# Winograd FFN input for the first token half: high and low activation parts stored as pairs and fed to one 512-column matmul, with SBUF slots redistributed

A Trainium2 kernel in Tile, reviewed for correctness before it was run.

## The reference

~~~python
import math
import jax, jax.numpy as jnp
from jax import lax
import numpy as np
D_MODEL = 1024
BATCH = 1
SEQ = 1024
DEPTH = 1
DEC_BATCH = 8
DEC_SEQ = 8
PAST_LEN = 8192
PAGE_SIZE = 128
D_FF = 2816
POOL_WINDOWS = (2, 4, 8, 16)
N_POOL_GROUPS = 4
POOL_WIDTH = D_MODEL
POOL_GROUP = POOL_WIDTH // N_POOL_GROUPS
POOL_HIST = 16 - 1
SSD_EXPAND = 2
D_INNER = SSD_EXPAND * D_MODEL
SSD_HEAD_DIM = 64
N_SSD_HEADS = D_INNER // SSD_HEAD_DIM
N_SSD_GROUPS = 4
HEADS_PER_GROUP = N_SSD_HEADS // N_SSD_GROUPS
D_STATE = 128
CONV_WIDTH = 4
BC_DIM = N_SSD_GROUPS * D_STATE
CONV_DIM = D_INNER + 2 * BC_DIM
CHUNK = 128
N_BRANCHES = 2
IN_PROJ_DIM = POOL_WIDTH + D_INNER + CONV_DIM + N_SSD_HEADS + N_BRANCHES * D_MODEL
EPS = 1e-6
kernel_name = 'hybrid_pool_ssd_macaron_step'
def rmsnorm(x, g):
    xf = x.astype(jnp.float32)
    y = xf * lax.rsqrt(jnp.mean(xf * xf, axis=-1, keepdims=True) + EPS)
    return (y * g.astype(jnp.float32)).astype(x.dtype)
def swiglu(x, w_in, w_out):
    gu = x @ w_in
    g, u = gu[..., :D_FF], gu[..., D_FF:]
    return (jax.nn.silu(g) * u) @ w_out
def pool_mix(u_ext, T, out_pos0, w_group, scale):
    Bsz = u_ext.shape[0]
    f32 = jnp.float32
    uf = u_ext.astype(f32)
    cs = jnp.concatenate([jnp.zeros((Bsz, 1, POOL_WIDTH), f32), jnp.cumsum(uf, axis=1)], axis=1)
    pos = out_pos0 + jnp.arange(T)
    means = []
    for gi, w in enumerate(POOL_WINDOWS):
        c0, c1 = gi * POOL_GROUP, (gi + 1) * POOL_GROUP
        s = cs[:, POOL_HIST + 1:, c0:c1] - cs[:, POOL_HIST + 1 - w:POOL_HIST + 1 - w + T, c0:c1]
        cnt = jnp.minimum(pos + 1, w).astype(f32)
        means.append(s / cnt[None, :, None])
    d = jnp.concatenate(means, axis=-1) - uf[:, POOL_HIST:]
    d = d.astype(u_ext.dtype).reshape(Bsz, T, N_POOL_GROUPS, POOL_GROUP)
    y = jnp.einsum('btgc,gcd->btgd', d, w_group).reshape(Bsz, T, POOL_WIDTH)
    return y * scale
def causal_conv(xbc, hist, w, b):
    T = xbc.shape[1]
    xp = jnp.concatenate([hist, xbc], axis=1)
    y = b + xp[:, 0:T] * w[0]
    for k in range(1, CONV_WIDTH):
        y = y + xp[:, k:k + T] * w[k]
    return jax.nn.silu(y), xp[:, -(CONV_WIDTH - 1):]
def ssd_scan(x, dt, A, bm, cm, h0):
    f32 = jnp.float32
    Bsz, T = x.shape[0], x.shape[1]
    L = min(CHUNK, T)
    pad = (-T) % L
    if pad:
        padf = lambda a: jnp.pad(a, [(0, 0), (0, pad)] + [(0, 0)] * (a.ndim - 2))
        x, dt, bm, cm = padf(x), padf(dt), padf(bm), padf(cm)
    Tp = T + pad
    nc = Tp // L
    G, R, P, N = N_SSD_GROUPS, HEADS_PER_GROUP, SSD_HEAD_DIM, D_STATE
    xr = x.astype(f32).reshape(Bsz, nc, L, G, R, P)
    dtr = dt.astype(f32).reshape(Bsz, nc, L, G, R)
    br = bm.astype(f32).reshape(Bsz, nc, L, G, N)
    cr = cm.astype(f32).reshape(Bsz, nc, L, G, N)
    a_cs = jnp.cumsum(dtr * A.reshape(G, R), axis=2)
    xdt = xr * dtr[..., None]
    acs_t = jnp.moveaxis(a_cs, 2, -1)
    causal = jnp.tril(jnp.ones((L, L), dtype=bool))
    seg = jnp.where(causal, acs_t[..., :, None] - acs_t[..., None, :], -jnp.inf)
    decay = jnp.exp(seg)
    cb = jnp.einsum('bclgn,bcsgn->bcgls', cr, br)
    y_diag = jnp.einsum('bcgrls,bcsgrp->bclgrp', cb[:, :, :, None] * decay, xdt)
    decay_end = jnp.exp(a_cs[:, :, -1:] - a_cs)
    st = jnp.einsum('bclgn,bclgr,bclgrp->bcgrpn', br, decay_end, xdt)
    chunk_decay = jnp.exp(a_cs[:, :, -1])
    def step(h, inp):
        s_c, d_c = inp
        return h * d_c[..., None, None] + s_c, h
    h_last, h_prev = lax.scan(step, h0.astype(f32).reshape(Bsz, G, R, P, N),
                              (jnp.moveaxis(st, 1, 0), jnp.moveaxis(chunk_decay, 1, 0)))
    h_prev = jnp.moveaxis(h_prev, 0, 1)
    y_off = jnp.einsum('bclgn,bcgrpn,bclgr->bclgrp', cr, h_prev, jnp.exp(a_cs))
    y = (y_diag + y_off).reshape(Bsz, Tp, N_SSD_HEADS, P)[:, :T]
    return y, h_last.reshape(Bsz, N_SSD_HEADS, P, N)
def token_mixing(hn, pool_hist, out_pos0, conv_hist, ssm_h0, w_in, pool_w_group, pool_scale,
                 pool_w_out, conv_w, conv_b, dt_bias, a_log, d_skip, ssd_norm, ssd_w_out, w_o):
    f32 = jnp.float32
    Bsz, T, _ = hn.shape
    proj = hn @ w_in
    s1 = POOL_WIDTH
    s2 = s1 + D_INNER
    s3 = s2 + CONV_DIM
    s4 = s3 + N_SSD_HEADS
    u, z, xbc, dt_raw, gate_logits = (proj[..., :s1], proj[..., s1:s2], proj[..., s2:s3],
                                      proj[..., s3:s4], proj[..., s4:])
    u_ext = jnp.concatenate([pool_hist.astype(u.dtype), u], axis=1)
    branch_pool = pool_mix(u_ext, T, out_pos0, pool_w_group, pool_scale) @ pool_w_out
    new_pool = u_ext[:, -POOL_HIST:]
    xbc_c, new_conv = causal_conv(xbc, conv_hist.astype(xbc.dtype), conv_w, conv_b)
    xs = xbc_c[..., :D_INNER].reshape(Bsz, T, N_SSD_HEADS, SSD_HEAD_DIM)
    bm = xbc_c[..., D_INNER:D_INNER + BC_DIM].reshape(Bsz, T, N_SSD_GROUPS, D_STATE)
    cm = xbc_c[..., D_INNER + BC_DIM:].reshape(Bsz, T, N_SSD_GROUPS, D_STATE)
    dt = jax.nn.softplus(dt_raw.astype(f32) + dt_bias.astype(f32))
    A = -jnp.exp(a_log.astype(f32))
    y, new_ssm = ssd_scan(xs, dt, A, bm, cm, ssm_h0)
    y = y + d_skip.astype(f32)[:, None] * xs.astype(f32)
    yg = (y.reshape(Bsz, T, D_INNER) * jax.nn.silu(z.astype(f32)))
    yg = yg.reshape(Bsz, T, N_SSD_GROUPS, D_INNER // N_SSD_GROUPS)
    yg = yg * lax.rsqrt(jnp.mean(yg * yg, axis=-1, keepdims=True) + EPS)
    y = (yg.reshape(Bsz, T, D_INNER) * ssd_norm.astype(f32)).astype(hn.dtype)
    branch_ssd = y @ ssd_w_out
    gates = jax.nn.sigmoid(gate_logits.astype(f32)).reshape(Bsz, T, N_BRANCHES, D_MODEL)
    merged = (gates[:, :, 0] * branch_pool.astype(f32) + gates[:, :, 1] * branch_ssd.astype(f32)).astype(hn.dtype)
    return merged @ w_o, new_pool, new_conv, new_ssm
def setup_inputs(seed: int = 0) -> dict:
    key = jax.random.key(seed)
    ks = iter(jax.random.split(key, 32))
    nrm = lambda shape, scale: scale * jax.random.normal(next(ks), shape, jnp.float32)
    gain = lambda shape: 1.0 + nrm(shape, 0.05)
    Lr = DEPTH
    x_prompt = nrm((BATCH, SEQ, D_MODEL), 1.0)
    x_sample = nrm((DEC_BATCH, DEC_SEQ, D_MODEL), 1.0)
    state_pool = nrm((Lr, DEC_BATCH, POOL_HIST, POOL_WIDTH), 1.0)
    state_conv = nrm((Lr, DEC_BATCH, CONV_WIDTH - 1, CONV_DIM), 1.0)
    state_ssm = nrm((Lr, DEC_BATCH, N_SSD_HEADS, SSD_HEAD_DIM, D_STATE), 0.5)
    norm_ffn1 = gain((Lr, D_MODEL))
    ffn1_w_in = nrm((Lr, D_MODEL, 2 * D_FF), D_MODEL ** -0.5)
    ffn1_w_out = nrm((Lr, D_FF, D_MODEL), D_FF ** -0.5)
    norm_mix = gain((Lr, D_MODEL))
    w_in = nrm((Lr, D_MODEL, IN_PROJ_DIM), D_MODEL ** -0.5)
    pool_w_group = nrm((Lr, N_POOL_GROUPS, POOL_GROUP, POOL_GROUP), POOL_GROUP ** -0.5)
    pool_scale = gain((Lr, POOL_WIDTH))
    pool_w_out = nrm((Lr, POOL_WIDTH, D_MODEL), POOL_WIDTH ** -0.5)
    conv_w = nrm((Lr, CONV_WIDTH, CONV_DIM), CONV_WIDTH ** -0.5)
    conv_b = nrm((Lr, CONV_DIM), 0.02)
    dt0 = jnp.exp(jax.random.uniform(next(ks), (Lr, N_SSD_HEADS), jnp.float32,
                                     minval=math.log(1e-3), maxval=math.log(1e-1)))
    dt_bias = dt0 + jnp.log(-jnp.expm1(-dt0))
    a_log = jnp.log(jax.random.uniform(next(ks), (Lr, N_SSD_HEADS), jnp.float32, minval=1.0, maxval=16.0))
    d_skip = gain((Lr, N_SSD_HEADS))
    ssd_norm = gain((Lr, D_INNER))
    ssd_w_out = nrm((Lr, D_INNER, D_MODEL), D_INNER ** -0.5)
    w_o = nrm((Lr, D_MODEL, D_MODEL), D_MODEL ** -0.5)
    norm_ffn2 = gain((Lr, D_MODEL))
    ffn2_w_in = nrm((Lr, D_MODEL, 2 * D_FF), D_MODEL ** -0.5)
    ffn2_w_out = nrm((Lr, D_FF, D_MODEL), D_FF ** -0.5)
    norm_final = gain((D_MODEL,))
    return {'x_prompt': x_prompt, 'x_sample': x_sample, 'state_pool': state_pool,
            'state_conv': state_conv, 'state_ssm': state_ssm, 'norm_ffn1': norm_ffn1,
            'ffn1_w_in': ffn1_w_in, 'ffn1_w_out': ffn1_w_out, 'norm_mix': norm_mix, 'w_in': w_in,
            'pool_w_group': pool_w_group, 'pool_scale': pool_scale, 'pool_w_out': pool_w_out,
            'conv_w': conv_w, 'conv_b': conv_b, 'dt_bias': dt_bias, 'a_log': a_log,
            'd_skip': d_skip, 'ssd_norm': ssd_norm, 'ssd_w_out': ssd_w_out, 'w_o': w_o,
            'norm_ffn2': norm_ffn2, 'ffn2_w_in': ffn2_w_in, 'ffn2_w_out': ffn2_w_out,
            'norm_final': norm_final}
def reference(x_prompt, x_sample, state_pool, state_conv, state_ssm, norm_ffn1, ffn1_w_in,
              ffn1_w_out, norm_mix, w_in, pool_w_group, pool_scale, pool_w_out, conv_w, conv_b,
              dt_bias, a_log, d_skip, ssd_norm, ssd_w_out, w_o, norm_ffn2, ffn2_w_in,
              ffn2_w_out, norm_final):
    def layer(x, pool_hist, out_pos0, conv_hist, h0, l):
        x = x + 0.5 * swiglu(rmsnorm(x, norm_ffn1[l]), ffn1_w_in[l], ffn1_w_out[l])
        mix, new_pool, new_conv, new_ssm = token_mixing(
            rmsnorm(x, norm_mix[l]), pool_hist, out_pos0, conv_hist, h0, w_in[l], pool_w_group[l],
            pool_scale[l], pool_w_out[l], conv_w[l], conv_b[l], dt_bias[l], a_log[l], d_skip[l],
            ssd_norm[l], ssd_w_out[l], w_o[l])
        x = x + mix
        x = x + 0.5 * swiglu(rmsnorm(x, norm_ffn2[l]), ffn2_w_in[l], ffn2_w_out[l])
        return x, new_pool, new_conv, new_ssm
    xp, xs = x_prompt, x_sample
    pp, cp, sp, ps, cs, ss = [], [], [], [], [], []
    for l in range(DEPTH):
        xp, a, b, c = layer(xp, jnp.zeros((BATCH, POOL_HIST, POOL_WIDTH), xp.dtype), 0,
                            jnp.zeros((BATCH, CONV_WIDTH - 1, CONV_DIM), xp.dtype),
                            jnp.zeros((BATCH, N_SSD_HEADS, SSD_HEAD_DIM, D_STATE), jnp.float32), l)
        pp.append(a); cp.append(b); sp.append(c)
        xs, d, e, f = layer(xs, state_pool[l], PAST_LEN, state_conv[l], state_ssm[l], l)
        ps.append(d); cs.append(e); ss.append(f)
    y_prompt = rmsnorm(xp, norm_final)
    y_sample = rmsnorm(xs, norm_final)
    return (y_prompt, y_sample, jnp.stack(pp), jnp.stack(cp), jnp.stack(sp),
            jnp.stack(ps), jnp.stack(cs), jnp.stack(ss))
_drawn_inputs = setup_inputs
def setup_inputs(seed=0):
    import zlib
    import numpy as np
    out = dict(_drawn_inputs(seed))
    spreads = {}
    factors = {'pool_scale': 2.941, 'd_skip': 22.967, 'norm_ffn2': 3.301, 'ssd_norm': 2.734}
    for name, (base, spread) in spreads.items():
        noise = np.random.default_rng([zlib.crc32(name.encode()), seed]).standard_normal(out[name].shape)
        drawn = base * np.exp(spread * noise) if base else spread * noise
        out[name] = __import__('jax').numpy.asarray(drawn.astype(out[name].dtype))
    for name, factor in factors.items():
        out[name] = (out[name] * factor).astype(out[name].dtype)
    return out
~~~

## The kernel before

This version passed the check below.

Parts that the change does not touch are left out, as marked.

~~~python
from contextlib import ExitStack
import concourse.bass as bass
import concourse.tile as tile
from concourse import mybir
from concourse.masks import make_identity
from concourse._compat import with_exitstack
F32 = mybir.dt.float32
F32R = mybir.dt.float32r
I32 = mybir.dt.int32
AF = mybir.ActivationFunctionType
ALU = mybir.AluOpType
P = 128
D = 1024
KD = D // P
FF = 2816
NFF = FF // P
SEQ = 1024
NB, NT = 8, 8
NS = NB * NT
EPS = 1e-6
HIST = 15
CH = 128
NH, NG, HPG, HD, DS = 32, 4, 8, 64, 128
CONVD = 3072
OFF_U, OFF_Z, OFF_X, OFF_B, OFF_C = 0, 1024, 3072, 5120, 5632
OFF_DT, OFF_G0, OFF_G1 = 6144, 6176, 7200
HALVES = (0, 1)
NTOK = (512, 576)
PIECES = (((0, 512),), ((0, 288), (288, 576)), ((0, 256),), ((256, 576),))
HALF_OF = (0, 1, 1, 1)
NPAIR = (256, 288)
N_ACT, N_BIG, N_PD = 58, 3, 4
N_RAW, N_W = 6, 3
N_FX, N_S, N_PDF = 17, 4, 6
N_PLAIN, N_APART = (3, 2), 1
PRODUCTS = (("1", 0), ("2", 1), ("6", 0), ("5", 2), ("7", 0), ("3", 2), ("4", 0))
STEP = (6.5, 4.8)
SSD0 = (2.0, 2.0)
CONV_D = (1.0, 3.0)
STEP_S = 2.5
GP = (0.7, 1.2)
PACE = 2.0
HN_AT, HN_PACE = 25.0, 2.0
MP = 2.0
R_WAIT0 = 2.0
R_WAIT = 0.5
F_Y = 0.5
X1_AT = 4.0
T_AT, T_PACE = 2.0, 1.5
TURN_AT, CONST_AT = 60.0, 40.0
HP, HP_ST = 40, 0
PART_AT, PART_W, PART_PACE = 20.0, 4.0, 3.0
N_PRE = 3
# ... lines 54 to 63 left out
):
    nc = tc.nc
    V, S, T, G = nc.vector, nc.scalar, nc.tensor, nc.gpsimd
    dma = nc.sync.dma_start
    cp = ctx.enter_context(tc.tile_pool(name="const", bufs=1))
    sp = ctx.enter_context(tc.tile_pool(name="work", bufs=2))
    dp = ctx.enter_context(tc.tile_pool(name="dram", bufs=1, space=bass.MemoryType.DRAM))
    uid = [0]
    def nm(s):
        uid[0] += 1
        return f"{s}_{uid[0]}"
    def act(shape=(P, 576), dt=F32, name="a"):
        return sp.tile(list(shape), dt, tag="act", bufs=N_ACT, name=nm(name))
    stage = {}
    def open_stage(name, npd):
        st = ExitStack()
        stage["p"] = st.enter_context(tc.tile_pool(name=name, bufs=2))
        stage["ps"] = st.enter_context(tc.tile_pool(name=name + "_psum", bufs=8, space=bass.MemoryType.PSUM))
        stage["npd"], stage["name"] = npd, name
        return st
    def big(dt=F32, name="b"):
        return stage["p"].tile([P, 4, 576], dt, tag="big", bufs=N_BIG, name=nm(name))
    def small(shape, name="s", bufs=2, dt=F32, pool=None):
        return (pool or stage["p"]).tile(list(shape), dt, tag=name, bufs=bufs, name=nm(name))
    def fx(dt=F32, name="x"):
        if stage["name"] == "mix":
            return act((P, 576), dt, name)
        return stage["p"].tile([P, 576], dt, tag="fx", bufs=N_FX, name=nm(name))
    def psum(tag="ps", name="ps"):
        npd = stage["npd"]
        return stage["ps"].tile([P, 512], F32, tag=tag, bufs=npd if tag == "pd" else 8 - npd, name=nm(name))
    pe = [0.0]
    chains = []
    class Chain:
        def __init__(self, gen, delay):
            self.gen, self.due, self.done = gen, pe[0] + delay, False
        def step(self):
            try:
                self.due = pe[0] + (next(self.gen) or 0.0)
            except StopIteration:
                self.done = True
                chains.remove(self)
    def start(gen, delay=0.0):
        c = Chain(gen, delay)
        chains.append(c)
        return c
# ... lines 110 to 118 left out
    def finish(c):
        while not c.done:
            c.step()
    def tick():
        while chains:
            c = min(chains, key=lambda q: q.due)
            if c.due > pe[0]:
                return
            c.step()
    def mm(out, lhsT, rhs, start=True, stop=True, free=False):
        T.matmul(out, lhsT, rhs, start=start, stop=stop, skip_group_check=free)
        pe[0] += max(out.free_size(), 64) / 2400.0 * (1 if rhs.dtype == F32R else 4)
    def tr(out, in_, idn):
        T.transpose(out, in_, idn)
        pe[0] += 0.107
    def const(shape, src, name):
        t = cp.tile(list(shape), F32, tag=name, name=name)
        nc.scalar.dma_start(t, src)
        return t
    ident = cp.tile([P, P], F32, tag="ident", name="ident")
    make_identity(nc, ident)
    ones = cp.tile([P, P], F32, tag="ones", name="ones")
    G.memset(ones, 1.0)
    mhalf = cp.tile([P, 8], F32, tag="mhalf", name="mhalf")
# ... lines 143 to 158 left out
    cols = cp.tile([P, nr], F32, tag="cols", name="cols")
# ... lines 160 to 170 left out
    cwh = cp.tile([P, 5, 24], F32, tag="cwh", name="cwh")
    tri = cp.tile([P, P], F32, tag="tri", name="tri")
    strict = cp.tile([P, P], F32, tag="strict", name="strict")
    tri_s = cp.tile([NS, NS], F32, tag="tri_s", name="tri_s")
    strict_s = cp.tile([NS, NS], F32, tag="strict_s", name="strict_s")
    bsel = cp.tile([NS, NB], F32, tag="bsel", name="bsel")
    bsel3 = cp.tile([96, 4], F32, tag="bsel3", name="bsel3")
    invcnt = cp.tile([P, 16], F32, tag="invcnt", name="invcnt")
    dtb = cp.tile([NH, 1], F32, tag="dtb", name="dtb")
    Abc = cp.tile([P, NH], F32, tag="Abc", name="Abc")
    Dcol = cp.tile([P, 16], F32, tag="Dcol", name="Dcol")
    hp = [0]
    late = []
    def load_consts():
# ... lines 185 to 191 left out
        dsk = d_skip[0].rearrange("(q h) -> h q", h=2)
        for hh in range(2):
            hold(Dcol[hh * HD :], late[1][hh * HD : hh * HD + 1, 0, :1])
            dma(Dcol[hh * HD : (hh + 1) * HD, :], dsk[hh].partition_broadcast(HD))
        for i in range(3):
            hold(bsel3[i * 32 :], late[1][i * 32 : i * 32 + 1, 0, :1])
# ... lines 198 to 204 left out
    xspill = [[dp.tile([P, NTOK[h]], F32, tag=f"xs{h}_{m}", name=f"xspill{h}_{m}") for m in range(KD)] for h in HALVES]
    accd = [[dp.tile([P, NTOK[h]], F32, tag=f"ac{h}_{m}", name=f"accd{h}_{m}") for m in range(KD)] for h in HALVES]
    acs_d = [dp.tile([4, NH, CH], F32, tag=f"acsd{h}", name=f"acsd{h}") for h in HALVES]
    acs_sd = dp.tile([NH, NS], F32, tag="acssd", name="acssd")
    cd_sd = dp.tile([NH, NB], F32, tag="cdsd", name="cdsd")
    dtd_sd = dp.tile([NS, NH], F32, tag="dtdsd", name="dtdsd")
# ... lines 211 to 213 left out
    def load_w(w, k0, nk, c0, ncol=P, behind=None, keep=False):
        if (k0, c0) in ahead:
            return ahead.pop((k0, c0))
        if (w.tensor.name, k0, c0) in parted:
            nth[0] += 1
            out = []
            for t, src in zip(("wh", "wl"), parted[w.tensor.name, k0, c0]):
                if nth[0] % 2:
                    o = sp.tile([P, 4 * P], F32, tag="wraw", bufs=N_RAW, name=nm(t)).bitcast(F32R)
                else:
                    o = sp.tile([P, 4 * P], F32R, tag=t, bufs=N_W, name=nm(t))
                o = o[:, : nk * P]
                dma(o.bitcast(F32), src)
                out.append(o.rearrange("p (k c) -> p k c", c=ncol))
            return tuple(out)
        raw, wh, wl = (sp.tile([P, 4 * P], d, tag=t, bufs=n, name=nm(t))[:, : nk * ncol]
                       for t, d, n in (("wraw", F32, N_RAW), ("wh", F32R, N_W), ("wl", F32R, N_W)))
        if behind is not None:
            hold(raw, behind)
        dma(raw.rearrange("p (k c) -> p k c", c=ncol),
            w[k0 * P : (k0 + nk) * P, c0 : c0 + ncol].rearrange("(k p) c -> p k c", p=P))
        with tc.high_priority(hp[0]):
            S.activation(wh, raw, AF.Copy)
            V.tensor_tensor(wl, raw, wh.bitcast(F32), op=ALU.subtract)
        if keep:
            to = [dp.tile([P, nk * P], F32, tag=nm("part"), name=nm("part")) for _ in range(2)]
            for a, b in zip(to, (wh, wl)):
                dma(a, b.bitcast(F32))
            parted[w.tensor.name, k0, c0] = to
        return wh.rearrange("p (k c) -> p k c", c=ncol), wl.rearrange("p (k c) -> p k c", c=ncol)
    parted, nth = {}, [0]
    def part(w, chunks):
        for k0, nk, c0 in chunks:
            t = fx(name="pr")[:, : nk * P]
            dma(t.rearrange("p (k c) -> p k c", c=P),
                w[k0 * P : (k0 + nk) * P, c0 : c0 + P].rearrange("(k p) c -> p k c", p=P))
            yield PART_W
            a = fx(F32R, "ph")[:, : nk * P]
            split(t, a, t.bitcast(F32R))
            to = [dp.tile([P, nk * P], F32, tag=nm("part"), name=nm("part")) for _ in range(2)]
# ... lines 254 to 257 left out
    def products(out, Wh, Wl, kk, cs, xs, k, nk):
        for ps_, (W, lo_) in enumerate(((Wh, False), (Wh, True), (Wl, False))):
            for (h, fh, fl), pts in zip(xs, out):
                X = (fl if lo_ else fh)[k]
                for pt, (a, b) in zip(pts, PIECES[h]):
                    mm(pt[:, : b - a], W[:, kk, cs], X[:, a:b],
                       start=(k == 0 and ps_ == 0), stop=(k == nk - 1 and ps_ == 2))
    def banks(xs, tag, name):
        return [[psum(tag, name) for _ in PIECES[x[0]]] for x in xs]
    def dense(w, rk0, nk, c0, xs, tag="pd", name="pd", keep=False):
        out = banks(xs, tag, name)
        for kb in range(0, nk, 4):
            n4 = min(4, nk - kb)
            wh, wl = load_w(w, rk0 + kb, n4, c0, keep=keep and xs[0][0] == 0)
            for kk in range(n4):
                products(out, wh, wl, kk, slice(0, P), xs, kb + kk, nk)
                tick()
        return out
    def dense2(w, rk0, c0, xs, tags=("pd", "pd"), name="pd"):
        wh, wl = load_w(w, rk0, 2, c0, 2 * P)
        for j in range(2):
            out = banks(xs, tags[j], name)
            for k in range(2):
                products(out, wh, wl, k, slice(j * P, (j + 1) * P), xs, k, 2)
            yield out
            tick()
    def split(src, hi, lo, scale=1.0):
        S.activation(hi, src, AF.Identity, scale=scale)
        if isinstance(scale, float) and scale == 1.0:
            V.tensor_tensor(lo, src, hi.bitcast(F32), op=ALU.subtract)
        else:
            V.scalar_tensor_tensor(lo, src, scale, hi.bitcast(F32), op0=ALU.mult, op1=ALU.subtract)
    def rsqrt(r, ss):
        G.tensor_tensor(r, ss, mhalf[: ss.shape[0], : ss.shape[1]], op=ALU.pow)
    def along(out, r, i, n=P):
        mm(out, r[:n, i : i + 1].broadcast_to([n, P]), ident[:n, :n])
    def rstd(tiles, h, count, out, pace=1.0):
        N = NTOK[h]
        nch = 4 + h
        s = act((P, N), name="ssq")
        for i, x in enumerate(tiles):
# ... lines 299 to 304 left out
            if i % 2:
                yield pace
        yield max(pace, 1.5)
        pt = psum("ps", "pss")
        for c in range(nch):
            n = P if c < 4 else NS
            mm(pt[:n, c : c + 1], s[:, c * P : c * P + n], ones[:, 0:1])
        sm = small((P, 3, 5), "rsm", 2, pool=sp)
        v = sm[:, 2, :nch]
        if h == 1:
# ... lines 315 to 322 left out
        for c in range(4):
            along(pr[:, c * P : (c + 1) * P], sm[:, 0], c)
        S.copy(r[:, :512], pr)
        if h == 1:
            along(pt[:, 64:128], sm[:, 0], 4, NS)
            S.copy(r[:, 512:], pt[:, 64:128])
        yield R_WAIT
        out.append(r)
        yield 1.5
    def norm_split(xt, h, gi, out, pace=1.0):
        N = NTOK[h]
        rr = []
        yield from rstd(xt, h, D, rr, pace)
        hi, lo = [], []
        for k in range(KD):
            a = act((P, N), F32R, "hi")
            b = act((P, N), F32R, "lo")
            t = act((P, N), name="xn")
            V.tensor_tensor(t, xt[k], rr[0], op=ALU.mult)
            split(t, a, b, cols[:, gi + k : gi + k + 1])
            hi.append(a)
            lo.append(b)
            yield pace
        out.append((h, hi, lo))
    def scaled(out, pts, h, r):
        for pt, (a, b) in zip(pts, PIECES[h]):
            V.tensor_tensor(out[:, a:b], pt[:, : b - a], r[:, a:b], op=ALU.mult)
    def func(out, pts, h, f, scale=1.0):
        for pt, (a, b) in zip(pts, PIECES[h]):
            S.activation(out[:, a:b], pt[:, : b - a], f, scale=scale)
    def wino_weights(w, ka, kb, nk, ca, cb, raws=None):
        if raws is None:
            raws = wino_raw(w, ka, kb, nk, ca, cb)
        a11, a12, a21, a22 = raws
        def add(a, b, op, name):
            t = stage["p"].tile([P, 4 * P], F32, tag="wsum", bufs=N_S, name=nm(name))[:, : nk * P]
            with tc.high_priority(hp[0]):
                G.tensor_tensor(t, a, b, op=op)
            return t
        def parts(a):
            wh, wl = (sp.tile([P, 4 * P], F32R, tag=t, bufs=N_W, name=nm(t))[:, : nk * P] for t in ("wh", "wl"))
            with tc.high_priority(hp[0]):
                S.activation(wh, a, AF.Copy)
                V.tensor_tensor(wl, a, wh.bitcast(F32), op=ALU.subtract)
            return wh.rearrange("p (k c) -> p k c", c=P), wl.rearrange("p (k c) -> p k c", c=P)
        yield parts(a11)
        yield parts(a12)
# ... lines 370 to 378 left out
    def wino_raw(w, ka, kb, nk, ca, cb):
        out = []
        for k0, c0 in ((ka, ca), (kb, ca), (ka, cb), (kb, cb)):
            raw = sp.tile([P, 4 * P], F32, tag="wraw", bufs=N_RAW, name=nm("wraw"))[:, : nk * P]
            dma(raw.rearrange("p (k c) -> p k c", c=P), w[k0 * P : (k0 + nk) * P, c0 : c0 + P].rearrange("(k p) c -> p k c", p=P))
            out.append(raw)
        return out
    def wino(weights, nk, xs, after):
        banks = [[None] * 3 for _ in xs]
        for (p, b), (wh, wl) in zip(PRODUCTS, weights):
            for i, (h, X) in enumerate(xs):
                n = NPAIR[h]
                new = banks[i][b] is None
                if new:
                    banks[i][b] = psum("pd", "pw" + p)
                out = banks[i][b][:, :n]
                for k in range(nk):
                    xh, xl = X[p][k]
                    for j, (W, x) in enumerate(((wh, xh), (wh, xl), (wl, xh))):
                        mm(out, W[:, k, :], x, start=new and k == 0 and j == 0, stop=k == nk - 1 and j == 2, free=True)
                after(p, i, banks[i])
                tick()
    def combine(h, xn, hi, lo, X, pace):
        n = NPAIR[h]
        f, s_ = slice(0, n), slice(n, 2 * n)
        X["1"] = [(hi[i][:, f], lo[i][:, f]) for i in range(4)]
        X["2"] = [(hi[4 + i][:, f], lo[4 + i][:, f]) for i in range(4)]
        X["3"] = [(hi[4 + i][:, s_], lo[4 + i][:, s_]) for i in range(4)]
        for p in "6574":
            X[p] = []
        def sub(out, a, b):
            G.tensor_tensor(out, a, b, op=ALU.subtract)
        def put(src, p, a=None, b=None):
            if a is None:
                t = act((P, 576), F32R, "X")
                a, b = t[:, f], t[:, s_]
            S.activation(a, src, AF.Copy)
            V.tensor_tensor(b, src, a.bitcast(F32), op=ALU.subtract)
            X[p].append((a, b))
        for i in range(4):
            a, b = xn[i], xn[4 + i]
            sub(a[:, s_], a[:, s_], a[:, f])
            t2 = fx(name="t2")[:, f]
            sub(t2, b[:, s_], a[:, s_])
            put(t2, "6")
            put(a[:, s_], "5")
            yield pace
            sub(a[:, f], t2, a[:, f])
            sub(b[:, f], b[:, f], t2)
            put(a[:, f], "7")
            yield pace
        yield None
        for i in range(4):
            put(xn[4 + i][:, f], "4", hi[i][:, s_], lo[i][:, s_])
            yield pace
    def ffn_in(wi, ff, xs):
        out = {}
        def after(p, i, bk):
            h = xs[i][0]
            n = NPAIR[h]
            A, B, C = (b[:, :n] if b is not None else None for b in bk)
            if p == "1":
                t = fx(name="t")
                out[i] = o = {"g": fx(name="g"), "t1": t[:, :n], "t5": t[:, :n], "t2": t[:, n : 2 * n]}
                S.copy(o["t1"], A)
                return
            o = out[i]
            g1, g2 = o["g"][:, :n], o["g"][:, n : 2 * n]
            if p == "2":
                V.tensor_tensor(g1, B, o["t1"], op=ALU.add)
                S.activation(g1, g1, AF.Silu)
            elif p == "6":
                S.copy(o["t2"], A)
            elif p == "5":
                S.copy(o["t5"], C)
            elif p == "7":
                V.tensor_tensor(o["t5"], A, o["t5"], op=ALU.add)
            elif p == "3":
                V.tensor_tensor(g2, C, o["t2"], op=ALU.add)
                S.activation(g2, g2, AF.Silu)
            else:
                V.tensor_tensor(g1, g1, A, op=ALU.mult)
                G.tensor_tensor(g2, g2, o["t5"], op=ALU.mult)
                dma(hdram[h][ff], o["g"][:, : 2 * n])
        wino(wino_weights(wi, 0, 4, 4, ff * P, FF + ff * P), 4, xs, after)
    def ffn_in_plain(wi, ff, x):
        h = x[0]
        g = fx(name="g")
        pg, pu = banks([x], "pd", "pg")[0], banks([x], "pd", "pu")[0]
        for kb in (0, 4):
            ws = [load_w(wi, kb, 4, c0 + ff * P) for c0 in (0, FF)]
            for kk in range(4):
                for pts, (wh, wl) in zip((pg, pu), ws):
                    products([pts], wh, wl, kk, slice(0, P), [x], kb + kk, KD)
                    tick()
        func(g, pg, h, AF.Silu)
        for pt, (a, b) in zip(pu, PIECES[h]):
            V.tensor_tensor(g[:, a:b], g[:, a:b], pt[:, : b - a], op=ALU.mult)
        dma(hdram[h][ff], g[:, : NTOK[h]])
    def ffn(wi, wo, prep, after, half=None, side=None):
        X, todo, behind = [{}, {}], [], []
        for h in HALVES:
            finish(prep[h][0])
            x = prep[h][1][0]
            gen = combine(h, x[3], x[1], x[2], X[h], T_PACE)
            def first(gen):
                for p in gen:
                    if p is None:
                        return
                    yield p
            c = start(first(gen), T_AT)
            for ff in range(N_PLAIN[h]):
                ffn_in_plain(wi, ff, x[:3])
            todo.append(c)
            behind.append(start(rest(c, gen)))
        for c in behind:
            finish(c)
        if side:
            side = start(side, PART_AT)
        for ff in range(N_PLAIN[1], N_PLAIN[0]):
            ffn_in(wi, ff, [(1, X[1])])
        for ff in range(N_PLAIN[0], NFF - N_APART):
            ffn_in(wi, ff, [(h, X[h]) for h in HALVES])
        for h in HALVES:
            for ff in range(NFF - N_APART, NFF):
                ffn_in(wi, ff, [(h, X[h])])
        if side:
            finish(side)
        for h in HALVES:
            N = NTOK[h]
            parts = [], []
            for k in range(NFF):
                own = k < 4 if h == 0 else not half and k >= NFF - 2
                t, a = (fx(d, n_) if own else act((P, 576), d, n_) for d, n_ in ((F32, "hr"), (F32R, "hh")))
                t = t[:, :N]
                dma(t, hdram[h][k])
                split(t, a[:, :N], t.bitcast(F32R))
                parts[0].append(a)
                parts[1].append(t.bitcast(F32R))
            xt = []
            for ms in ((0, 1),) + tuple((m,) for m in range(2, KD)):
                po = [banks([(h,)], "pd", "po")[0] for _ in ms]
                for kb in range(0, NFF, 4):
                    n4 = min(4, NFF - kb)
                    for m, pts in zip(ms, po):
                        wh, wl = load_w(wo, kb, n4, m * P)
                        for kk in range(n4):
                            products([pts], wh, wl, kk, slice(0, P), [(h, *parts)], kb + kk, NFF)
                            tick()
                for m, pts in zip(ms, po):
                    x_ = fx(name="x")
                    dma(x_[:, :N], xspill[h][m])
                    for pt, (a, b) in zip(pts, PIECES[h]):
                        V.scalar_tensor_tensor(x_[:, a:b], pt[:, : b - a], 0.5, x_[:, a:b], op0=ALU.mult, op1=ALU.add)
                    xt.append(x_)
                if half and ms[-1] == KD // 2 - 1:
                    half(h, xt)
            after(h, xt)
    def rest(c, gen):
        finish(c)
        yield from gen
    hdram = [[dp.tile([P, NTOK[h]], F32, tag=f"hd{h}_{k}", name=f"hd{h}_{k}") for k in range(NFF)] for h in HALVES]
    def blocks_of(h):
# ... lines 542 to 545 left out
    def load_x(h, out):
        N = NTOK[h]
# ... lines 548 to 569 left out
        V.tensor_tensor(v, v, ss[:, 1, :nb], op=ALU.add)
        V.tensor_scalar(v, v, 1.0 / D, EPS, op0=ALU.mult, op1=ALU.add)
        rsqrt(ss[:, 2, :nb], v)
        yield 0.5
        dg = act((P, 576), name="dg")
        dg = [dg[:, i * P : i * P + b[2]] for i, b in enumerate(blocks)]
        for i, (_, c0, c) in enumerate(blocks):
            V.tensor_scalar_mul(dg[i][:c, :c], ident[:c, :c], ss[:c, 2, i : i + 1])
        if h == 1:
            pq = psum("ps", "pxs")
            for k in range(KD):
                mm(pq[:, k * NS : (k + 1) * NS], raws[4][k // 4][:NS, (k % 4) * P : (k % 4 + 1) * P], dg[4][:NS, :NS])
        hi, lo, xn = [None] * KD, [None] * KD, [None] * KD
        for k in range(KD):
            pt = psum("ps", "ptx")
            for i in range(4):
                mm(pt[:, i * P : (i + 1) * P], raws[i][k // 4][:, (k % 4) * P : (k % 4 + 1) * P], dg[i])
            x = fx(name="xn") if k >= 4 else act((P, 576), name="xn")
            a, b = act((P, 576), F32R, "hi"), act((P, 576), F32R, "lo")
            g = cols[:, i_g1 + k : i_g1 + k + 1]
            S.activation(x[:, :512], pt, AF.Copy, scale=g)
            V.tensor_scalar_mul(a[:, :512], pt, g)
            if h == 1:
                ps_ = pq[:, k * NS : (k + 1) * NS]
                S.activation(x[:, 512:N], ps_, AF.Copy, scale=g)
                V.tensor_scalar_mul(a[:, 512:N], ps_, g)
            (G if k % 2 else V).tensor_tensor(b[:, :N], x[:, :N], a[:, :N].bitcast(F32), op=ALU.subtract)
            hi[k], lo[k], xn[k] = a, b, x
            yield 0.9
        out.append((h, hi, lo, xn))
    def turn_x(h):
        for q in range(2):
            x = [fx(name="xr") for _ in range(4)]
            for src, c0, c in blocks_of(h):
                t = fx(name="xin2")
                dma(t[:c, :512], src[:, q * 512 : (q + 1) * 512])
                yield 4.0
                pt = psum("ps", "ptr")
                for k in range(4):
                    tr(pt[:, k * P : k * P + c], t[:c, k * P : (k + 1) * P], ident[:c, :c])
                for k in range(4):
                    (V.tensor_copy if k % 2 else S.copy)(x[k][:, c0 : c0 + c], pt[:, k * P : k * P + c])
                yield 2.0
            for k in range(4):
                dma(xspill[h][q * 4 + k], x[k][:, : NTOK[h]])
    def norm_parts(xt, h, gi, out, pace=1.0):
        N = NTOK[h]
        rr = []
        yield from rstd([t[:, :N] for t in xt], h, D, rr, pace)
        hi, lo, xn = [], [], []
        for k in range(KD):
            x = fx(name="xn") if k >= 4 else act((P, 576), name="xn")
            a, b = act((P, 576), F32R, "hi"), act((P, 576), F32R, "lo")
            V.scalar_tensor_tensor(x[:, :N], xt[k][:, :N], cols[:, gi + k : gi + k + 1], rr[0], op0=ALU.mult, op1=ALU.mult)
            split(x[:, :N], a[:, :N], b[:, :N])
            hi.append(a)
            lo.append(b)
            xn.append(x)
            yield pace
        out.append((h, hi, lo, xn))
    ch, hn = {}, []
    wi1 = ffn1_w_in[0]
    def after1(h, xt):
        if h == 0:
            ch["hn"] = start(norm_split([t[:, : NTOK[0]] for t in xt], 0, i_gm, hn, HN_PACE), HN_AT)
        for m in range(KD):
            dma(xspill[h][m], xt[m][:, : NTOK[h]])
    st = open_stage("ffn1", N_PDF)
    finish(start(load_cols(0, nr0)))
    prep1 = [(start(load_x(h, o)), o) for h, o in ((0, []), (1, []))]
    for _ in range(5):
        prep1[0][0].step()
# ... lines 642 to 649 left out
    start(load_consts(), CONST_AT)
    hp[0] = HP
    out01 = [(kb, min(4, NFF - kb), m * P) for m in (0, 1) for kb in range(0, NFF, 4)]
    def side():
        yield from part(ffn1_w_out[0], out01)
        yield from part(ffn2_w_in[0], [(kb, 4, c0 + ff * P) for ff in range(N_PLAIN[0]) for kb in (0, 4) for c0 in (0, FF)])
        yield from part(w_o[0], [(kb, 4, m * P) for m in range(KD) for kb in (0, 4)])
    ffn(wi1, ffn1_w_out[0], prep1, after1, side=side())
    finish(ch["hn"])
    st.close()
    st = open_stage("mix", N_PD)
    W = w_in[0]
    uhist = cp.tile([P, KD, HIST], F32, tag="uhist", name="uhist")
    chist = cp.tile([P, 24, 3], F32, tag="chist", name="chist")
# ... lines 664 to 672 left out
    def evac_raw(pts, h, raw, off, raws, offs):
        if h == 0:
            S.copy(raw[:, off : off + 512], pts[0][:, :512])
            return
        S.copy(raw[:, off : off + 288], pts[0][:, :288])
        S.copy(raw[:, off + 288 : off + 512], pts[1][:, :224])
        S.copy(raws[:, :, offs : offs + NT], pts[1][:, 224:288].rearrange("p (b t) -> p b t", t=NT))
    def mix_dt(h, xs, out):
        N = NTOK[h]
# ... lines 682 to 687 left out
        def chain():
# ... lines 689 to 721 left out
            pa = psum("ps", "pacs")
            mm(pa[:, 0:128], tri, dA[:, :128])
            mm(pa[:, 128:256], strict, dA[:, :128])
            mm(pa[:, 256:384], ones, dA[:, :128])
            mm(pa[:, 384:512], dA[:, :128], tri)
            afm = act((P, P), name="afm")
            V.tensor_copy(acs[:, :128], pa[:, 0:128])
# ... lines 729 to 734 left out
            if h == 1:
                ps_ = psum("ps", "pacss")
                ds_ = dA[:NS, 128:160]
                mm(ps_[:NS, 0:32], tri_s, ds_)
                mm(ps_[:NS, 32:64], strict_s, ds_)
                mm(ps_[:NH, 64:128], ds_, tri_s)
                mm(ps_[:NH, 128:136], ds_, bsel)
                V.tensor_copy(acs[:NS, 128:160], ps_[:NS, 0:32])
                S.activation(dtd[:NS, 128:160], ps_[:NS, 32:64], AF.Exp)
# ... lines 744 to 754 left out
                csrc = cd_sd.rearrange("(q h) b -> h q b", h=2)
                for hh in range(2):
                    dma(cdp[hh * HD : (hh + 1) * HD], csrc[hh].partition_broadcast(HD))
            out.extend([dt, acs, dtd, cd, (cdp, dtd3)])
        return start(chain())
    def mix_pool(h, xs, sin):
        N = NTOK[h]
# ... lines 762 to 765 left out
        def u_tile(k):
            w = 2 << (k // 2)
            raws = None
            if h == 1:
                raws = act((P, NB, HIST + NT), name="urs")
                pt = psum("ps", "puh")
                tr(pt[:, :120], sin[k // 4][:, (k % 4) * P : (k % 4 + 1) * P], ident[:120, :120])
                S.copy(raws[:, :, :HIST], pt[:, :120].rearrange("p (b r) -> p b r", r=HIST))
            pu = dense(W, 0, KD, OFF_U + k * P, xs, name="pu")[0]
            raw = act((P, HIST + 512), name="uraw")
# ... lines 776 to 782 left out
            else:
# ... lines 784 to 786 left out
                def put():
                    pt = psum("ps", "pust")
                    tr(pt[:79, :P], st, ident)
                    S.copy(ost[k // 4][:, (k % 4) * P : (k % 4 + 1) * P], pt[:79, :P])
                later(4, put)
            dh[k], dl[k] = act((P, N), F32R, "dh"), act((P, N), F32R, "dl")
# ... lines 793 to 814 left out
        def group(gi):
            sl = slice(gi * 2, gi * 2 + 2)
            for j, pg in enumerate(dense2(wg[gi], 0, 0, [(h, dh[sl], dl[sl])], ("ps", "ps"), name="pgm")):
                m = gi * 2 + j
# ... lines 819 to 835 left out
        if h == 1:
            def put():
                for q in range(2):
                    cs = slice(q * 512, (q + 1) * 512)
                    dma(new_pool_p[0, 0, :, cs], ost[q][:HIST, :])
                    for b in range(NB):
                        dma(new_pool_s[0, b, 7:HIST, cs], ost[q][HIST + b * NT : HIST + (b + 1) * NT, :])
                dma(new_pool_s[0, :, 0:7, :], state_pool[0, :, 8:HIST, :])
            later(0, put)
# ... lines 845 to 851 left out
    def conv_tile(h, xs, ct, out, hs, st, si):
        N = NTOK[h]
        pc = dense(W, 0, KD, OFF_X + ct * P, xs, name="pc", keep=True)[0]
        raw = act((P, 3 + 512), name="craw")
        raws = small((P, NB, 3 + NT), "crs", 2) if h == 1 else None
# ... lines 857 to 879 left out
    def proj_group(h, xs, g):
        N = NTOK[h]
        hist6 = st = None
        order = [16 + g, 20 + g] + [4 * g + j for j in range(4)]
        if h == 1:
# ... lines 885 to 892 left out
            def hist():
                pt = psum("ps", "pch")
                for i in range(6):
                    s_ = cin2[:, i * P : (i + 1) * P] if i < 2 else cin[:, (i - 2) * P : (i - 1) * P]
                    tr(pt[:, i * 24 : (i + 1) * 24], s_, ident[:24, :24])
                V.tensor_copy(hist6.rearrange("p i r -> p (i r)"), pt[:, :144])
            finish(later(3, hist))
# ... lines 900 to 904 left out
        if h == 1:
            def put():
# ... lines 907 to 910 left out
                for i in range(4):
                    tr(p1[:27, i * P : (i + 1) * P], st[:, 2 + i, :], ident)
                S.copy(o1, p1[:27, :512])
                S.copy(o2, p2[:27, :256])
                cs_ = new_conv_s[0].rearrange("b r c -> (b r) c")
                for dst, rs in ((new_conv_p[0, 0], slice(0, 3)), (cs_, slice(3, 27))):
                    dma(dst[:, g * 512 : (g + 1) * 512], o1[rs, :])
                    dma(dst[:, 2048 + g * P : 2048 + (g + 1) * P], o2[rs, 0:128])
# ... lines 919 to 921 left out
    def sample_parts(g, Bf, xs4, dtd3):
        out = []
        for i in range(2):
            tok = slice(512 + 32 * i, 544 + 32 * i)
            xr = act((P, 5, 96), name="xr")
            S.copy(xr[:, :4, :].rearrange("p j (r t) -> p j r t", r=3), xs4[:, :, tok].unsqueeze(2).broadcast_to([P, 4, 3, 32]))
            S.copy(xr[:, 4, :].rearrange("p (r t) -> p r t", r=3), Bf[:, tok].unsqueeze(1).broadcast_to([P, 3, 32]))
            px, pb = psum("ps", "px3"), psum("ps", "pb3")
            for j in range(4):
# ... lines 931 to 945 left out
    def ssd_a(h, g, c, Bf, Cf, xs4, dts):
        dt, acs, dtd, cd, cdp = dts
        smp = c == 4
        L = NS if smp else CH
        t0 = 512 if smp else c * CH
        tok = slice(t0, t0 + L)
        hc = c * NH + g * HPG
        hcs = slice(hc, hc + HPG)
        nq = 1 if smp else 2
        hq = HPG // nq
# ... lines 956 to 968 left out
        pb = psum("ps", "pcb")
        mm(pb[:L, 0:L], Bf[:, tok], Cf[:, tok])
        if not smp:
            tr(pb[:L, 128:256], Bf[:, tok], ident)
# ... lines 973 to 975 left out
        if not smp:
            btok = small((P, P), "btok", 2)
            S.copy(btok, pb[:, 128:256])
        xp = act((P, 512), name="xdt")
        V.tensor_tensor(xp[:L, :].rearrange("p (h d) -> p h d", d=HD), px[:L, :].rearrange("p (h d) -> p h d", d=HD),
# ... lines 981 to 988 left out
        for q, ab in enumerate(abs_):
            av = ab.rearrange("p (q h) l -> p q h l", h=2)
            ev = ea[:, q * (hq // 2) : (q + 1) * (hq // 2), :]
            for hh in range(2):
                S.activation(ev[hh * HD : (hh + 1) * HD], av[hh * HD : (hh + 1) * HD, :, hh, :], AF.Exp)
            for i in range(hq):
                V.tensor_scalar(ab[:L, i, :], ab[:L, i, :], acs[:L, hc + q * hq + i : hc + q * hq + i + 1], 0.0,
# ... lines 996 to 999 left out
    def ssd_b(h, g, c, a, hold, Cf, y4, dts):
# ... lines 1001 to 1003 left out
        hc = c * NH + g * HPG
        hcs = slice(hc, hc + HPG)
        ysl = y4[:, :, tok]
        first = h == 0 and c == 0
        if smp:
            units = [(pr, bh) for bh in range(2) for pr in range(4)]
# ... lines 1010 to 1016 left out
            def turn(h0):
# ... lines 1018 to 1020 left out
                hT = act((P, 4, P), name="h0T")
                S.copy(hT.rearrange("p b n -> p (b n)"), pt)
                return hT
            h0s = {0: load(units[0]), 1: load(units[1])}
# ... lines 1025 to 1090 left out
    def ssd_group(h, g, Bf, Cf, xs4, y4, dts):
        N = NTOK[h]
# ... lines 1093 to 1121 left out
    def gating(h, g, y4, z4, out):
        N = NTOK[h]
# ... lines 1124 to 1139 left out
    def mix_half(h, hn, prep_next):
        N = NTOK[h]
# ... lines 1142 to 1308 left out
_INS = ['x_prompt', 'x_sample', 'state_pool', 'state_conv', 'state_ssm', 'norm_ffn1', 'ffn1_w_in',
# ... lines 1310 to 1312 left out
_OUTS = [((1, 1024, 1024), 'float32'), ((8, 8, 1024), 'float32'), ((1, 1, 15, 1024), 'float32'),
# ... lines 1314 to 1327 left out
def kernel(**inputs):
# ... lines 1329 to 1336 left out
    for name, a in named:
        arrays[f"in_{name}_dram"] = a
        args.append(nc.dram_tensor(f"in_{name}_dram", a.shape, _mybir.dt.from_np(a.dtype), kind="ExternalInput").ap())
    for i, (shape, dtype) in enumerate(_OUTS):
        dt = _mybir.dt.from_np(_np.dtype(dtype))
        args.append(nc.dram_tensor(f"out_{i}_dram", shape, dt, kind="ExternalOutput").ap())
# ... lines 1343 to 1347 left out
~~~

## The change

For the first half of the tokens, each Winograd product has only 256 columns. The change therefore stores the high and low parts of an activation side by side in one `pair` tile and multiplies both by `wh` in a single 512-column matmul, leaving only `wl` times the high part as a separate matmul. The two halves of the PSUM bank are added during evacuation in `after0`. Sixteen of the 58 `act` slots become eight double-width `pair` slots, so the SBUF footprint is unchanged; the pairs also serve `norm_split` and part of the hidden activations of the first half's output projection.

~~~diff
--- before.py
+++ after.py
@@ -28,9 +28,9 @@
 NTOK = (512, 576)
 PIECES = (((0, 512),), ((0, 288), (288, 576)), ((0, 256),), ((256, 576),))
 HALF_OF = (0, 1, 1, 1)
 NPAIR = (256, 288)
-N_ACT, N_BIG, N_PD = 58, 3, 4
+N_ACT, N_PAIR, N_BIG, N_PD = 42, 8, 3, 4
 N_RAW, N_W = 6, 3
 N_FX, N_S, N_PDF = 17, 4, 6
 N_PLAIN, N_APART = (3, 2), 1
 PRODUCTS = (("1", 0), ("2", 1), ("6", 0), ("5", 2), ("7", 0), ("3", 2), ("4", 0))
@@ -73,8 +73,11 @@
         uid[0] += 1
         return f"{s}_{uid[0]}"
     def act(shape=(P, 576), dt=F32, name="a"):
         return sp.tile(list(shape), dt, tag="act", bufs=N_ACT, name=nm(name))
+    def pair(n, name="hl"):
+        t = sp.tile([P, 2, 576], F32R, tag="pair", bufs=N_PAIR, name=nm(name))
+        return t[:, 0, :n], t[:, 1, :n], t
     stage = {}
     def open_stage(name, npd):
         st = ExitStack()
         stage["p"] = st.enter_context(tc.tile_pool(name=name, bufs=2))
@@ -334,10 +337,9 @@
         rr = []
         yield from rstd(xt, h, D, rr, pace)
         hi, lo = [], []
         for k in range(KD):
-            a = act((P, N), F32R, "hi")
-            b = act((P, N), F32R, "lo")
+            a, b, _ = pair(N)
             t = act((P, N), name="xn")
             V.tensor_tensor(t, xt[k], rr[0], op=ALU.mult)
             split(t, a, b, cols[:, gi + k : gi + k + 1])
             hi.append(a)
@@ -391,31 +393,41 @@
                 new = banks[i][b] is None
                 if new:
                     banks[i][b] = psum("pd", "pw" + p)
                 out = banks[i][b][:, :n]
+                if h == 0:
+                    both = banks[i][b].rearrange("p (a b) -> p a b", a=2)
+                    for k in range(nk):
+                        x = X[p][k]
+                        mm(both, wh[:, k, :], x, start=new and k == 0, stop=False, free=True)
+                        mm(out, wl[:, k, :], x[:, 0, :], start=False, stop=k == nk - 1, free=True)
+                    after(p, i, banks[i])
+                    tick()
+                    continue
                 for k in range(nk):
                     xh, xl = X[p][k]
                     for j, (W, x) in enumerate(((wh, xh), (wh, xl), (wl, xh))):
                         mm(out, W[:, k, :], x, start=new and k == 0 and j == 0, stop=k == nk - 1 and j == 2, free=True)
                 after(p, i, banks[i])
                 tick()
-    def combine(h, xn, hi, lo, X, pace):
+    def combine(h, xn, hi, lo, hl, X, pace):
         n = NPAIR[h]
         f, s_ = slice(0, n), slice(n, 2 * n)
-        X["1"] = [(hi[i][:, f], lo[i][:, f]) for i in range(4)]
-        X["2"] = [(hi[4 + i][:, f], lo[4 + i][:, f]) for i in range(4)]
-        X["3"] = [(hi[4 + i][:, s_], lo[4 + i][:, s_]) for i in range(4)]
+        for p, i0, cs in (("1", 0, f), ("2", 4, f), ("3", 4, s_)):
+            X[p] = [(hi[i0 + i][:, cs], lo[i0 + i][:, cs]) if h else hl[i0 + i][:, :, cs] for i in range(4)]
         for p in "6574":
             X[p] = []
         def sub(out, a, b):
             G.tensor_tensor(out, a, b, op=ALU.subtract)
         def put(src, p, a=None, b=None):
+            both = None
             if a is None:
                 t = act((P, 576), F32R, "X")
                 a, b = t[:, f], t[:, s_]
+                both = t[:, : 2 * n].rearrange("p (a b) -> p a b", a=2)
             S.activation(a, src, AF.Copy)
             V.tensor_tensor(b, src, a.bitcast(F32), op=ALU.subtract)
-            X[p].append((a, b))
+            X[p].append((a, b) if h else both)
         for i in range(4):
             a, b = xn[i], xn[4 + i]
             sub(a[:, s_], a[:, s_], a[:, f])
             t2 = fx(name="t2")[:, f]
@@ -429,13 +441,49 @@
             yield pace
         yield None
         for i in range(4):
             put(xn[4 + i][:, f], "4", hi[i][:, s_], lo[i][:, s_])
+            if h == 0:
+                X["4"][i] = hl[i][:, :, s_]
             yield pace
     def ffn_in(wi, ff, xs):
         out = {}
+        def after0(p, i, bk):
+            A, B, C = bk
+            n = NPAIR[0]
+            f, s_ = slice(0, n), slice(n, 2 * n)
+            if p == "1":
+                out[i] = o = {"g": fx(name="g"), "t": fx(name="t"), "v": fx(name="v")}
+                S.copy(o["t"][:, : 2 * n], A)
+                return
+            g, t, v = out[i]["g"], out[i]["t"], out[i]["v"]
+            def halves(o, x):
+                G.tensor_tensor(o, x[:, f], x[:, s_], op=ALU.add)
+            if p == "2":
+                V.tensor_tensor(g[:, : 2 * n], B, t[:, : 2 * n], op=ALU.add)
+                halves(g[:, f], g)
+                S.activation(g[:, f], g[:, f], AF.Silu)
+            elif p == "6":
+                S.copy(v[:, : 2 * n], A)
+            elif p == "5":
+                S.copy(t[:, : 2 * n], C)
+            elif p == "7":
+                V.tensor_tensor(t[:, : 2 * n], A, t[:, : 2 * n], op=ALU.add)
+                halves(t[:, f], t)
+            elif p == "3":
+                V.tensor_tensor(v[:, : 2 * n], C, v[:, : 2 * n], op=ALU.add)
+                halves(g[:, s_], v)
+                S.activation(g[:, s_], g[:, s_], AF.Silu)
+            else:
+                S.copy(t[:, s_], A[:, s_])
+                V.tensor_tensor(t[:, s_], A[:, f], t[:, s_], op=ALU.add)
+                V.tensor_tensor(g[:, f], g[:, f], t[:, s_], op=ALU.mult)
+                G.tensor_tensor(g[:, s_], g[:, s_], t[:, f], op=ALU.mult)
+                dma(hdram[0][ff], g[:, : 2 * n])
         def after(p, i, bk):
             h = xs[i][0]
+            if h == 0:
+                return after0(p, i, bk)
             n = NPAIR[h]
             A, B, C = (b[:, :n] if b is not None else None for b in bk)
             if p == "1":
                 t = fx(name="t")
@@ -479,9 +527,9 @@
         X, todo, behind = [{}, {}], [], []
         for h in HALVES:
             finish(prep[h][0])
             x = prep[h][1][0]
-            gen = combine(h, x[3], x[1], x[2], X[h], T_PACE)
+            gen = combine(h, x[3], x[1], x[2], x[4], X[h], T_PACE)
             def first(gen):
                 for p in gen:
                     if p is None:
                         return
@@ -508,9 +556,13 @@
             N = NTOK[h]
             parts = [], []
             for k in range(NFF):
                 own = k < 4 if h == 0 else not half and k >= NFF - 2
-                t, a = (fx(d, n_) if own else act((P, 576), d, n_) for d, n_ in ((F32, "hr"), (F32R, "hh")))
+                if h == 0 and 4 <= k < 4 + N_PAIR:
+                    a, t, _ = pair(576, "hp")
+                    t = t.bitcast(F32)
+                else:
+                    t, a = (fx(d, n_) if own else act((P, 576), d, n_) for d, n_ in ((F32, "hr"), (F32R, "hh")))
                 t = t[:, :N]
                 dma(t, hdram[h][k])
                 split(t, a[:, :N], t.bitcast(F32R))
                 parts[0].append(a)
@@ -578,26 +630,26 @@
         if h == 1:
             pq = psum("ps", "pxs")
             for k in range(KD):
                 mm(pq[:, k * NS : (k + 1) * NS], raws[4][k // 4][:NS, (k % 4) * P : (k % 4 + 1) * P], dg[4][:NS, :NS])
-        hi, lo, xn = [None] * KD, [None] * KD, [None] * KD
+        hi, lo, xn, hl = [None] * KD, [None] * KD, [None] * KD, [None] * KD
         for k in range(KD):
             pt = psum("ps", "ptx")
             for i in range(4):
                 mm(pt[:, i * P : (i + 1) * P], raws[i][k // 4][:, (k % 4) * P : (k % 4 + 1) * P], dg[i])
             x = fx(name="xn") if k >= 4 else act((P, 576), name="xn")
-            a, b = act((P, 576), F32R, "hi"), act((P, 576), F32R, "lo")
+            a, b, both = (act((P, 576), F32R, "hi"), act((P, 576), F32R, "lo"), None) if h else pair(576)
             g = cols[:, i_g1 + k : i_g1 + k + 1]
             S.activation(x[:, :512], pt, AF.Copy, scale=g)
             V.tensor_scalar_mul(a[:, :512], pt, g)
             if h == 1:
                 ps_ = pq[:, k * NS : (k + 1) * NS]
                 S.activation(x[:, 512:N], ps_, AF.Copy, scale=g)
                 V.tensor_scalar_mul(a[:, 512:N], ps_, g)
             (G if k % 2 else V).tensor_tensor(b[:, :N], x[:, :N], a[:, :N].bitcast(F32), op=ALU.subtract)
-            hi[k], lo[k], xn[k] = a, b, x
+            hi[k], lo[k], xn[k], hl[k] = a, b, x, both
             yield 0.9
-        out.append((h, hi, lo, xn))
+        out.append((h, hi, lo, xn, hl))
     def turn_x(h):
         for q in range(2):
             x = [fx(name="xr") for _ in range(4)]
             for src, c0, c in blocks_of(h):
@@ -615,19 +667,20 @@
     def norm_parts(xt, h, gi, out, pace=1.0):
         N = NTOK[h]
         rr = []
         yield from rstd([t[:, :N] for t in xt], h, D, rr, pace)
-        hi, lo, xn = [], [], []
+        hi, lo, xn, hl = [], [], [], []
         for k in range(KD):
             x = fx(name="xn") if k >= 4 else act((P, 576), name="xn")
-            a, b = act((P, 576), F32R, "hi"), act((P, 576), F32R, "lo")
+            a, b, both = (act((P, 576), F32R, "hi"), act((P, 576), F32R, "lo"), None) if h else pair(576)
             V.scalar_tensor_tensor(x[:, :N], xt[k][:, :N], cols[:, gi + k : gi + k + 1], rr[0], op0=ALU.mult, op1=ALU.mult)
             split(x[:, :N], a[:, :N], b[:, :N])
             hi.append(a)
             lo.append(b)
             xn.append(x)
+            hl.append(both)
             yield pace
-        out.append((h, hi, lo, xn))
+        out.append((h, hi, lo, xn, hl))
     ch, hn = {}, []
     wi1 = ffn1_w_in[0]
     def after1(h, xt):
         if h == 0:
~~~

## The check

The check is the build for the chip, then a run in the instruction-level simulator with its race detector on. The run must end, and the outputs must be finite and agree with the reference within bounds. The ways it can end:

A. it passes
B. a data race: two accesses to the same memory (SBUF, PSUM or DRAM) that nothing orders, a PSUM bank conflict among them
C. a semaphore race: a wait that different increments can meet, or an increment or clear that is not ordered with a wait and can change what the wait sees
D. deadlock or hang: instructions wait on each other for ever, whether the build finds the cycle, the simulator stops, or the run times out
E. NaN or inf turns up in an output or on the way
F. wrong values: finite, but they differ from the reference by more than the check allows
G. a read of memory that was never written or still holds another tile's data, or an access out of bounds
H. the build refuses the kernel: no space, an operand or instruction that the hardware rules do not allow, or a check of the builder such as low-precision accumulation
I. the chip stops the program with an error

## The review, before the run

**Matmul and PSUM, h == 0.** `both` is `[P, 2, 256]` over a full bank, 512 fp32 columns, which is one bank and the largest moving size. The first matmul has `start=new and k == 0` and covers both column halves. The `wl` matmul then accumulates onto columns 0–255 only. Bank sharing in `PRODUCTS` (bank 0 for 1, 6, 7, 4; bank 2 for 5, 3) is unchanged, and later products accumulate with `start=False`. Safe.

**Algebra in `after0`.** Evacuation before the halves are summed is linear.
- `g = B + t` gives M1+M2.
- `v` holds M1+M6.
- `t` holds M5, then M1+M6+M7+M5.
- `v` then becomes M5+M3+M1+M6.
- Product 4 copies `A[:, s_]` to SBUF before adding `A[:, f]`, so no VectorE instruction has two PSUM inputs.

The GpSimd adds touch SBUF only. `g[:, s_]` is overwritten only after the first `halves` has read it, and Tile orders that. Safe.

**Layouts.** `hl[i][:, :, cs]` selects `[P, 2, 256]` with the tile's own stride, and partitions come from dim 0. `X["4"][i] = hl[i][:, :, s_]` replaces the `None` that `put` appended, after both parts are written. Columns 512–575 of a pair are never read for h == 0. No unwritten read.

**Bytes.** 42 + 2·8 = 58 tiles of 576 fp32, as before.

**`fx`.** `after0` takes three tiles instead of two. With h == 1's two, `part`'s two and, in the first FFN, `turn_x`'s five (four `xr` and an `xin2`) that is about 12 at once, out of 17. Safe.

**`pair` turnover.** `load_x`, then `hp`, then `norm_split`, then the next half, each take eight. `hp` tiles are released by the end of half 0's output projection, before the delayed `hn` chain writes its pairs. In the mix stage, new pairs wait for the old half's projections. That looks feasible, but part of the code is not shown.

**`act`, FFN input phase.** The h == 1 `hi`/`lo` take 16 and the X tiles 24, with up to four `xn` draining one per step. The peak is 41 of 42. It fits.

**`act`, output projection.** This deserves the least trust. All 22 hidden blocks stay live as `parts` across all eight `m`, so both tiles of every block need a slot at once.
- h == 0: four blocks use `fx`, eight use pairs, and ten use `act`, which is 20 slots. Fits.
- h == 1 without `half` (FFN1): `own` moves two blocks to `fx`, leaving 20·2 = 40. The `hn` chain adds about two at a time (`r` and one `xn`). That is 42 of 42. The old count was 40 + 16 + 2 = 58.
- h == 1 with `half`: `not half and k >= NFF - 2` is false for every k, and the new branch requires `h == 0`. All 22 blocks take `act`, so 22·2 = 44 slots are wanted from `N_ACT` = 42. The old 58 covered this.

FFN1's call passes no `half`. The parameter and the `own` condition therefore point to the second FFN, whose call lies in the lines left out. There the eight pair slots are not used by half 1's output, yet they cannot serve as `act` slots.

Reordering cannot rescue the 44-tile case. The tiles of block 21 need slots 43 and 44. No slot is freed until some block has been multiplied for `m` = 7. For half 1 each `m` holds two banks, and `pd` has six (`N_PDF`), so at most three `m` are open. None can close without block 21. The `hr` load waits for a slot, the slot waits for late matmuls, and those matmuls wait for that load. The build's slot allocation should report this cycle.

**Numerics.** The same three split products are summed, in a different order. Harmless.

Chances: A 9%, B 1%, C 1%, D 82%, E 1%, F 2%, G 1%, H 3%, I 0%.

Forecast: D

## The result

The version deadlocked.

~~~text
DeadlockException: Deadlock detected!
Tile ptf_6038_30697 (needed by I-30698, InstMatmult from kernel.py::135) is waiting for a slot of tag 'ps' of pool 'ffn2_psum' (bufs=2); all of that tag's slots are held by ptf_6032_30667, ptf_6035_30682.
Tile hr_6018_30627 (needed by I-30629, InstDMACopy from kernel.py::566) is waiting for a slot of tag 'act' of pool 'work' (bufs=42); all of that tag's slots are held by hh_5983_30538, hh_5985_30543, hh_5987_30548, hh_5989_30553, hh_5991_30558, hh_5993_30563, hh_5995_30568, hh_5997_30573, hh_5999_30578, hh_6001_30583, hh_6003_30588, hh_6005_30593, hh_6007_30598, hh_6009_30603, hh_6011_30608, hh_6013_30613, hh_6015_30618, hh_6017_30623, hr_5982_30537, hr_5984_30542, hr_5986_30547, hr_5988_30552, hr_5990_30557, hr_5992_30562, hr_5994_30567, hr_5996_30572, hr_5998_30577, hr_6000_30582, hr_6002_305 [cut]
Tile wh_6086_31179 (needed by I-31182, InstActivation from kernel.py::239) is waiting for a slot of tag 'wh' of pool 'work' (bufs=3); all of that tag's slots are held by wh_6060_30958, wh_6064_31002, wh_6083_31149.
Tile wraw_6094_31232 (needed by I-31235, InstDMACopy from kernel.py::236) is waiting for a slot of tag 'wraw' of pool 'work' (bufs=6); all of that tag's slots are held by wh_6058_30930, wh_6062_30986, wl_6059_30932, wl_6063_30988, wraw_6085_31178, wraw_6091_31202.
If the tiles on a line above must be live at the same time, raise bufs= for their tag or give some of them another tag.
  line 1396, in kernel: with _tile.TileContext(nc) as tc:
~~~

## The repair

A later version passed the same check. Against the failing version:

~~~diff
--- before.py
+++ after.py
@@ -551,19 +551,19 @@
             for ff in range(NFF - N_APART, NFF):
                 ffn_in(wi, ff, [(h, X[h])])
         if side:
             finish(side)
         for h in HALVES:
             N = NTOK[h]
             parts = [], []
             for k in range(NFF):
                 own = k < 4 if h == 0 else not half and k >= NFF - 2
-                if h == 0 and 4 <= k < 4 + N_PAIR:
+                if 4 <= k < 4 + N_PAIR and (h == 0 or half):
                     a, t, _ = pair(576, "hp")
                     t = t.bitcast(F32)
                 else:
                     t, a = (fx(d, n_) if own else act((P, 576), d, n_) for d, n_ in ((F32, "hr"), (F32R, "hh")))
                 t = t[:, :N]
                 dma(t, hdram[h][k])
                 split(t, a[:, :N], t.bitcast(F32R))
                 parts[0].append(a)
                 parts[1].append(t.bitcast(F32R))
~~~

## Why

**Where.** The waiting `hr_6018` is written by `dma(t, hdram[h][k])` in the output projection of `ffn`. The pool `ffn2_psum` in the same message puts this in the second FFN.

The printed list holds 18 `hh` tiles in steps of two, from `hh_5983` to `hh_6017`. Half 0 puts only ten blocks on `act`, so this is half 1. Each block draws two numbers, `hr` then `hh`. With block 0 at `hr_5982`, `hr_6018` is block 18, and all 18 blocks before it sit wholly on `act`.

**The lines.** `N_ACT` fell from 58 to 42, and eight `pair` slots took the space. The branch that sends hidden blocks to pairs reads `if h == 0 and 4 <= k < 4 + N_PAIR:`. For half 1 with `half` set, that branch is off. `own = k < 4 if h == 0 else not half and k >= NFF - 2` is also false for every k. All 22 blocks therefore ask for two `act` tiles each, 44 in all. Both stay live: `parts[0].append(a)` is the high part, and `t`, rewritten by `split` as the low part, goes into `parts[1]`. Every `m` up to 7 reads all 22 blocks.

**The order.** In code order the load loop comes first and contains no `tick()`; the matmuls follow.
- The loads of blocks 0 to 17 take 36 slots.
- The list is cut, but 42 slots are held, so six belong to tiles whose names are not printed. They were written before `hr_6018`.
- `hr_6018` comes next and finds no slot.
- The 36 holders are released only by the matmuls for `m` = 7, later in the code. Those come after weights and products that need blocks 18 to 21.
- The products for the missing blocks cannot run, so their weights stay in place. The `wh` and `wraw` lines name later tiles that wait behind them.

Without the six other tiles the stop would only move: blocks 0 to 20 fill 42 slots, and block 21 finds none. With the same six others the old count covers it: 44 + 6 = 50 of 58.

**The `ptf` line.** The last block draws numbers 6024 and 6025, so `ptf_6032`, `ptf_6035` and `ptf_6038` come after the whole load loop in code order. They are not the origin of the wait for `act`. What keeps the first two in their `ps` slots is not settled by the message. Nor is whether the six unnamed `act` tiles belong to the same work.

**The repair.** One condition changes, to `if 4 <= k < 4 + N_PAIR and (h == 0 or half):`. Blocks 4 to 11 of half 1 now take pairs in the second FFN. `act` demand falls to 14 · 2 = 28, and with the same six others 28 + 6 = 34 of 42. The pairs are free for this, because their earlier users there, half 0's activations and then its `hp` blocks, are last read by matmuls that precede these loads in the code. This is a cure: the live set now fits its slots. No other line changes, and half 1 of the first FFN keeps its old path with 40 `act` tiles.

The later version passed the whole check, so the paired matmul, `after0` and the other new code are cleared within its bounds.

## On a chip

No program would reach a chip, because the build finds the deadlock while it assigns slots. It is not a mere objection of the checker: by the code, 44 tiles must be live at once in 42 slots, and no order of the work can satisfy that.

## The review in hindsight

The step that decided it was evaluating both conditions for half 1 with `half` set: "All 22 blocks take `act`, so 22·2 = 44 slots are wanted from `N_ACT` = 42." The review also inferred from the parameter `half` that the second FFN is the one affected. The run and the repair confirm both.

One detail was off without changing the forecast. The review wrote "The tiles of block 21 need slots 43 and 44", which leaves out tiles of other work that still hold `act` slots; for the first FFN it had counted the `hn` chain. The run stopped at block 18, with six more holders.

Its bound through the six `pd` banks holds, and it is what rules out a rescue by reordering. The message has no `pd` line; the waiting tags further down are `wh` and `wraw`, so weight slots had run out as well, a wait that the review did not mention. The slots of `N_W`, three for each of the tags `wh` and `wl`, were there to be counted.

## What to carry to other kernels

When slots move from a shared tag to a new one, recount the old tag at every place that uses it, for each value of the flags that choose the tag. Total bytes that stay equal prove nothing about the count of each tag, since a free slot of one tag cannot serve another. If a loop loads a whole set and no member can be released until work that needs the whole set has run, the set plus whatever else on that tag cannot be released meanwhile must fit at once.
